# A change to a kernel

A Trainium2 kernel in Tile. Each change is traced through the code before it is run; then its result is given, and at the end why.

## The inputs

From the reference program:

~~~python
D_MODEL = 1024
BATCH = 1
SEQ = 1024
DEPTH = 1
DEC_BATCH = 1
DEC_SEQ = 32
PAST_LEN = 512
CHUNK = 64
N_META = 16
Q_BLOCK = 128
SB_HEADS = 8
SB_HEAD_DIM = 64
SB_WIDTH = SB_HEADS * SB_HEAD_DIM
HG_HEADS = 4
HG_HEAD_DIM = 128
HG_WIDTH = HG_HEADS * HG_HEAD_DIM
D_FF = 2816
EPS = 1e-6
IN_SPLITS = [SB_WIDTH, SB_WIDTH, SB_WIDTH, HG_WIDTH, HG_WIDTH, HG_WIDTH, HG_WIDTH, D_MODEL, D_MODEL]
N_IN = sum(IN_SPLITS)
kernel_name = 'streaming_stickbreak_hgrn2_macaron'
_drawn_inputs = setup_inputs
def setup_inputs(seed: int = 0) -> dict:
    key = jax.random.key(seed)
    ks = jax.random.split(key, 32)
    nrm = lambda k, s, sc: jax.random.normal(k, s, jnp.float32) * sc
    gain = lambda k, s: 1.0 + 0.02 * jax.random.normal(k, s, jnp.float32)
    L_cache = N_META + PAST_LEN
    return {
        'x_prompt': nrm(ks[0], (BATCH, SEQ, D_MODEL), 1.0),
        'x_sample': nrm(ks[1], (DEC_BATCH, DEC_SEQ, D_MODEL), 1.0),
        'cache_sb_k': nrm(ks[2], (DEPTH, DEC_BATCH, L_cache, SB_HEADS, SB_HEAD_DIM), 1.0),
        'cache_sb_v': nrm(ks[3], (DEPTH, DEC_BATCH, L_cache, SB_HEADS, SB_HEAD_DIM), 1.0),
        'state_hgrn': nrm(ks[4], (DEPTH, DEC_BATCH, HG_HEADS, HG_HEAD_DIM, HG_HEAD_DIM), 0.5),
        'meta_tokens': nrm(ks[5], (N_META, D_MODEL), 1.0),
        'ffn1_norm': gain(ks[6], (DEPTH, D_MODEL)),
        'ffn1_w_gate': nrm(ks[7], (DEPTH, D_MODEL, D_FF), D_MODEL ** -0.5),
        'ffn1_w_up': nrm(ks[8], (DEPTH, D_MODEL, D_FF), D_MODEL ** -0.5),
        'ffn1_w_down': nrm(ks[9], (DEPTH, D_FF, D_MODEL), D_FF ** -0.5),
        'mix_norm': gain(ks[10], (DEPTH, D_MODEL)),
        'w_in': nrm(ks[11], (DEPTH, D_MODEL, N_IN), D_MODEL ** -0.5),
        'b_gate': nrm(ks[12], (DEPTH, 2 * D_MODEL), 0.02),
        'hg_lb_logits': nrm(ks[13], (DEPTH + 1, HG_WIDTH), 0.1),
        'hg_out_norm': gain(ks[14], (DEPTH, HG_WIDTH)),
        'w_branch_a': nrm(ks[15], (DEPTH, SB_WIDTH, D_MODEL), SB_WIDTH ** -0.5),
        'w_branch_b': nrm(ks[16], (DEPTH, HG_WIDTH, D_MODEL), HG_WIDTH ** -0.5),
        'w_out': nrm(ks[17], (DEPTH, D_MODEL, D_MODEL), D_MODEL ** -0.5),
        'ffn2_norm': gain(ks[18], (DEPTH, D_MODEL)),
        'ffn2_w_gate': nrm(ks[19], (DEPTH, D_MODEL, D_FF), D_MODEL ** -0.5),
        'ffn2_w_up': nrm(ks[20], (DEPTH, D_MODEL, D_FF), D_MODEL ** -0.5),
        'ffn2_w_down': nrm(ks[21], (DEPTH, D_FF, D_MODEL), D_FF ** -0.5),
        'final_norm': gain(ks[22], (D_MODEL,)),
    }
def setup_inputs(seed=0):
    import zlib
    import numpy as np
    out = dict(_drawn_inputs(seed))
    spreads = {}
    factors = {'ffn1_norm': 5.47,
     'b_gate': 22.554,
     'hg_out_norm': 64.0,
     'ffn2_norm': 8.0,
     'final_norm': 7.965,
     'cache_sb_k': 8.0,
     'cache_sb_v': 6.738}
    for name, (base, spread) in spreads.items():
        noise = np.random.default_rng([zlib.crc32(name.encode()), seed]).standard_normal(out[name].shape)
        drawn = base * np.exp(spread * noise) if base else spread * noise
        out[name] = __import__('jax').numpy.asarray(drawn.astype(out[name].dtype))
    for name, factor in factors.items():
        out[name] = (out[name] * factor).astype(out[name].dtype)
    return out
~~~

## The kernel

This version passes the check below. Parts that the changes do not touch are left out, as marked.

~~~python
from contextlib import ExitStack
import numpy as np
import concourse.bass as bass
import concourse.tile as tile
from concourse import mybir
from concourse._compat import with_exitstack
F32 = mybir.dt.float32
F32R = mybir.dt.float32r
BF16 = mybir.dt.bfloat16
AF = mybir.ActivationFunctionType
ALU = mybir.AluOpType
AX = mybir.AxisListType
P = 128
D = 1024
KC = D // P
N_META = 16
SEQ = 1024
NS = 32
T = N_META + SEQ + NS
SAMP0 = N_META + SEQ
TT = ((0, 400), (400, 384), (784, 288))
TD = ((16, 384), (400, 384), (784, 288))
TW = 400
# ... lines 24 to 30 stand in the diff
HD = 64
HG = 4
L_CACHE = 528
EPS = 1e-6
NEG = -1.0e30
COL_QA, COL_KA, COL_VA, COL_ZF, COL_IH, COL_QH, COL_G, COL_GA, COL_GB = (
    0, 512, 1024, 1536, 2048, 2560, 3072, 3584, 4608)
BL = 32
GW = 384
LEVELS = (64, 32, 16, 8, 4, 2, 1)
NF = len(LEVELS) - 1
def _constants():
    ident = np.eye(P, dtype=np.float32)
# ... lines 44 to 49 left out
    for L in LEVELS[2:]:
        same = (s[:, None] // (2 * L)) == (s[None, :] // (2 * L))
        left = (s[:, None] // L) % 2 == 0
        right = (s[None, :] // L) % 2 == 1
        masks.append((same & left & right).astype(np.float32))
    masks.append(np.eye(BL, dtype=np.float32))
# ... lines 56 to 58 left out
C_ID, C_ON, C_CA, C_SM, C_HG, C_END = 0, 128, 256, 384, 416, 416 + NF * BL
BANKS = {"mm": 2, "z": 4, "tr": 1, "o": 1}
def rev(ap):
    last = ap.ap[-1]
# ... lines 63 to 65 left out
def tile_encoder_step(ctx, tc, x_prompt, x_sample, cache_k, cache_v, state_hgrn, meta_tokens,
# ... lines 67 to 71 left out
    V, A, G = nc.vector, nc.scalar, nc.gpsimd
    class InOrder:
        on, last = False, None
        def queue(self, made):
            if self.on:
                if self.last is not None:
                    tc.add_manual_dep(made.ins, self.last.name, order, reason="order")
                self.last = made.ins
            return made
        def matmul(self, *args, **more):
            return self.queue(nc.tensor.matmul(*args, **more))
        def transpose(self, *args, **more):
            return self.queue(nc.tensor.transpose(*args, **more))
    PE = InOrder()
    table = {"set": None, "used": []}
    order = mybir.DependencyInfo(mybir.DependencyClass.NoSync, mybir.DependencyReason.DATA)
    def functions(name):
        load = A.preload_act_table_set(name).ins
        for i in table["used"]:
            tc.add_manual_dep(load, i.name, order, reason="table")
        table["set"], table["used"], table["name"] = load, [], name
    def act(out, in_, func, **more):
        i = A.activation(out, in_, func, **more).ins
        tc.add_manual_dep(i, table["set"].name, order, reason="table")
# ... lines 96 to 109 stand in the diff
    ident = cst[:, C_ID:C_ID + P]
    causal = cst2[:, :P]
    smask = cst2[:, C_SM - C_CA:C_SM - C_CA + NS]
    hmask = cst2[:, C_HG - C_CA:C_HG - C_CA + NF * BL]
    ones = cst[:, C_ON:C_ON + P]
    gains = base.tile([P, 3, KC], F32, name="gains")
    nc.gpsimd.dma_start(gains[:, 0, :], ffn1_norm[0].rearrange("(k p) -> p k", p=P))
    identb = base.tile([P, P], BF16, name="identb")
    causalb = base.tile([P, P], BF16, name="causalb")
    epsb = base.tile([P, 1], F32, name="epsb")
    V.memset(epsb, EPS)
    oneb = base.tile([P, 1], F32, name="oneb")
    V.memset(oneb, 1.0)
    functions("natural_log_exp_and_others")
    class Wide:
        def __init__(self, tag, dt):
            self.tiles = [base.tile([P, KC, max(n, SLOTS[j] * QW // 2)], dt, tag=f"{tag}{j}", name=f"{tag}{j}")
                          for j, (_, n) in enumerate(TT)]
        def __getitem__(self, key):
            p, k, s = key
            for tile_, (t0, n) in zip(self.tiles, TT):
# ... lines 131 to 133 left out
    big = Wide
    def weights(parts, own=None):
        raw = wp.tile([P, D], F32, tag="raw", name="raw", bufs=2)
        n = 0
        for src, k in parts:
            m = src.shape[-1]
            dst = raw[:, n:n + k * m]
            if k > 1:
                nc.sync.dma_start(dst.rearrange("p (k m) -> p k m", k=k),
                                  src.rearrange("(k p) m -> p k m", p=P))
            else:
                nc.sync.dma_start(dst, src)
            n += k * m
        if own is None:
            hi = wp.tile([P, D], F32R, tag="whi", name="whi")
            lo = wp.tile([P, D], F32R, tag="wlo", name="wlo")
        else:
            hi, lo = own()
        A.activation(hi, raw, AF.Copy)
        V.tensor_tensor(lo, raw, hi.bitcast(F32), op=ALU.subtract)
        return hi, lo
    mark = [None]
    def products(ps, n, terms):
        last = len(terms) - 1
        for j, (wh, wl, xh, xl) in enumerate(terms):
            PE.matmul(ps[:, :n], wh, xh, start=(j == 0), stop=False)
            PE.matmul(ps[:, :n], wh, xl, start=False, stop=False)
            mark[0] = PE.matmul(ps[:, :n], wl, xh, start=False, stop=(j == last)).ins
    def ktile(w, k):
        return w[:, k * P:(k + 1) * P]
    def split(dst_h, dst_l, src):
        A.activation(dst_h, src, AF.Copy)
        V.tensor_tensor(dst_l, src, dst_h.bitcast(F32), op=ALU.subtract)
    width = [TW]
    homes = {"junk": ("ms", 1), "diag": ("ys", 1)}
    def temp(pool, tag, bufs=2):
        tag, bufs = homes.get(tag, (tag, bufs))
        return pool.tile([P, width[0]], F32, tag=tag, name=f"t_{tag}", bufs=bufs)
    def normalise(pool, srcs, xh, xl, j, R, t0, n):
        s = slice(t0, t0 + n)
        for k in range(KC):
            g = gains[:, j, k:k + 1]
            A.activation(xh[:, k, s], srcs[k], AF.Copy, scale=g)
            V.scalar_tensor_tensor(xl[:, k, s], srcs[k], g, xh[:, k, s].bitcast(F32),
                                   op0=ALU.mult, op1=ALU.subtract)
        tots = []
        for first, last, eng in ((0, 5, G), (5, KC, V)):
            tot = temp(pool, "tot")
            A.activation(tot[:, :n], srcs[first], AF.Square)
            for k in range(first + 1, last):
                sq = temp(pool, "sq")
                A.activation(sq[:, :n], srcs[k], AF.Square)
                eng.tensor_tensor(tot[:, :n], tot[:, :n], sq[:, :n], op=ALU.add)
            tots.append(tot)
        def finish():
            ps = bank(rotate=True)
            PE.matmul(ps[:, :n], ones, tots[0][:, :n], start=True, stop=False)
            PE.matmul(ps[:, :n], ones, tots[1][:, :n], start=False, stop=True)
            scale_rows(pool, ps, R, t0, n)
        waiting.append(finish)
    waiting = []
    def finish_one():
        while waiting:
            waiting.pop(0)()
    def scale_rows(pool, ps, R, t0, n, eng=G):
        s = slice(t0, t0 + n)
        ms = pool.tile([P, width[0]], F32, tag="ms", name="ms", bufs=1)[:, :n]
        y = pool.tile([P, width[0]], F32, tag="ys", name="ys", bufs=1)[:, :n]
        A.activation(ms, ps[:, :n], AF.Identity, scale=1.0 / D, bias=epsb)
        act(y, ms, AF.Ln)
        act(y, y, AF.Exp, scale=-0.5)
        eng.tensor_tensor(ms, ms, y, op=ALU.mult)
        eng.tensor_tensor(ms, ms, y, op=ALU.mult)
        eng.tensor_scalar(ms, ms, -0.5, 1.5, op0=ALU.mult, op1=ALU.add)
        eng.tensor_tensor(R[:, s], y, ms, op=ALU.mult)
    def chunks(acc, t0, n):
        return [acc[:, k, t0:t0 + n] for k in range(KC)]
    def silu(out, in_):
        if table["name"] != "silu_and_others":
            functions("silu_and_others")
        act(out, in_, AF.Silu)
    x1_dram = dram.tile([P, KC, T], F32, name="x1_dram")
# ... lines 216 to 222 stand in the diff
    def constants():
        nc.sync.dma_start(cst2, const[:, C_CA:])
        for j, g in ((1, mix_norm), (2, ffn2_norm)):
            nc.sync.dma_start(gains[:, j, :], g[0].rearrange("(k p) -> p k", p=P))
        nc.sync.dma_start(bg, b_gate[0].rearrange("(k p) -> p k", p=P))
        nc.sync.dma_start(hgn, hg_out_norm[0].rearrange("(k p) -> p k", p=P))
        for l in range(2):
            nc.sync.dma_start(lg[:, l, :], hg_lb_logits[l].rearrange("(k p) -> p k", p=P))
    def slots(tag, j, dt, n=None, qw=QW):
        n = SLOTS[j] if n is None else n
        return base.tile([P, n, 4, qw], dt, tag=f"{tag}{j}", name=f"{tag}{j}s")
    def product(ps, w, x, first):
        wh, wl = w
        xh, xl = x
        n = xh.shape[-1]
        for k in range(4):
            for j, (a, b) in enumerate(((wh, xh), (wh, xl), (wl, xh))):
# ... lines 240 to 256 stand in the diff
            qw, where = self.qw, self.where
            gw = self.ahead.pop(c) if c in self.ahead else self.block(self.w_gate, c)
            uw = self.block(self.w_up, c)
            g = self.tile("g", [P, T])
            for q in range(4):
                before(q)
                b, th = divmod(q, 2)
                pss = []
                for wh, wl in (gw, uw):
                    ps = bank(rotate=True)
                    for kh in range(2):
                        ks = slice(kh * 512, (kh + 1) * 512)
                        product(ps, (wh[:, ks], wl[:, ks]), self.B[kh, th, b], kh == 0)
                    pss.append(ps)
# ... lines 271 to 277 stand in the diff
            h = wp.tile([P, D], F32R, tag="whi", name="whi")
            l = wp.tile([P, D], F32R, tag="wlo", name="wlo")
            split(h[:, :n], l[:, :n], raw)
            return [(h[:, x:x + 512], l[:, x:x + 512]) for x in range(0, n, 512)]
        def unit(self, w, i, gs, gate):
            qw, where, hilo, X = self.qw, self.where, self.hilo, self.X
            raws = []
            for x in range(2):
                raw = self.tile("raw2", [P, D]) if x else wp.tile([P, D], F32, tag="raw", name="raw", bufs=2)
                c = 2 * i + x
                nc.sync.dma_start(raw.rearrange("p (k m) -> p k m", k=KC),
                                  w[0][:, c * P:(c + 1) * P].rearrange("(k p) m -> p k m", p=P))
                raws.append(raw)
            a11, a12, a21, a22 = (r[:, x:x + 512] for r in raws for x in (0, 512))
            A11, A12 = hilo(raws[0], D)
            sa = self.tile("S", [P, D])
            s2, s1 = sa[:, :512], sa[:, 512:]
            V.tensor_tensor(s1, a21, a22, op=ALU.add)
            V.tensor_tensor(s2, s1, a11, op=ALU.subtract)
            S2, S1 = hilo(sa, D)
            sb = self.tile("S", [P, D])
            V.tensor_tensor(sb[:, :512], a11, a21, op=ALU.subtract)
            V.tensor_tensor(sb[:, 512:], a12, s2, op=ALU.subtract)
            S3, S4 = hilo(sb, D)
            A22, = hilo(a22, 512)
            def out(c, th, b, part, ps):
                to = where(gs[c], th, b)
                if gate:
                    if part is not None:
                        V.tensor_tensor(to, part, ps[:, :qw], op=ALU.add)
                    silu(to, ps[:, :qw] if part is None else to)
                else:
# ... lines 310 to 387 stand in the diff
        def extra(j, dt):
            return pool.tile([P, 4, QW], dt, tag=f"xe{j}", name=f"xe{j}", bufs=1)
        sources = ((meta_tokens, 0, N_META), (x_prompt[0], N_META, SEQ), (x_sample[0], SAMP0, NS))
        def load(dst, p0, t0, n):
            for src, c, r in sources:
                a, b = max(t0, c), min(t0 + n, c + r)
                if a < b:
                    nc.sync.dma_start(dst[p0 + a - t0:p0 + b - t0], src[a - c:b - c])
        ODD = QW - 2 * P
        odds = pool.tile([P, D], F32, tag="xe3", name="odds", bufs=1)
        G.memset(odds, 0.0)
        rows = []
        for q in range(4):
            for h in range(2):
                tag, n = (("g", 4), ("g", 4), ("raw2", 2), ("S", 2))[q]
                xt = pool.tile([P, D], F32, tag=tag, name="xt", bufs=n)
                load(xt, 0, q * QW + h * P, P)
                rows.append(xt)
            if q == 0:
                for x in range(4):
                    load(odds, 32 * x, x * QW + 2 * P, ODD)
        half = base.tile([P, 4], F32, name="half")
        V.memset(half, -0.5)
        R = base.tile([P, T], F32, tag="R", name="R")
        functions("silu_and_others")
        def scales(tiles):
# ... lines 414 to 416 left out
            for j, xt in enumerate(tiles):
                for h in range(2):
                    junk = temp(pool, "junk")
                    A.activation(junk.bitcast(BF16)[:, :512], xt[:, h * 512:(h + 1) * 512], AF.Square,
                                 accum_out=ss[:, h, j:j + 1])
            ms, y, r1 = ss[:, 0, :m], ss[:, 1, :m], ss[:, 2, :m]
# ... lines 423 to 446 left out
        last = [extra(j, F32) for j in range(2)]
        def value(kh, th, b):
            return last[b] if (kh, th) == (1, 0) else plain[b][:, {(0, 0): 0, (0, 1): 1, (1, 1): 2}[kh, th]]
        def columns(q):
            b, th = divmod(q, 2)
# ... lines 452 to 466 left out
        def sums(b):
# ... lines 468 to 481 left out
            if b == 0:
                X["T2", b] = extra(2, F32R), extra(3, F32R)
                X["T3", b] = free[:, 0], free[:, 1]
                X["spare"] = free[:, 2]
            else:
                X["T2", b] = free[:, 0], free[:, 1]
                X["T3", b] = free[:, 2], extra(1, F32R)
            split(*X["T2", b], t2)
            split(*X["T3", b], t3)
            return t4
        def columns_ahead(q):
            if q == 0:
                r = scales(rows[0:2] + [odds])
                found.append(r[2])
                spread(0, r[:2], found[0])
                columns(0)
            if q < 3:
                spread(q + 1, scales(rows[2 * q + 2:2 * q + 4]), found[0])
                columns(q + 1)
        found = []
        ff.plain(0, columns_ahead)
        t4s = [sums(b) for b in range(2)]
        ff.plain(1)
        constants()
        for b in range(2):
            X["T4", b] = B[0, 1, b]
# ... lines 508 to 525 stand in the diff
        def project(col, evac, tiles=TT):
            project_all([(col, evac)], tiles)
        def project_all(units, tiles=TT, rotate=False, between=None):
            ws = [weights([(w_in[0][:, col:col + P], KC)]) for col, _ in units]
            pending = []
            for t0, n in tiles:
                for (wh, wl), (_, evac) in zip(ws, units):
                    ps = bank("mm", rotate=rotate)
                    products(ps, n, [(ktile(wh, k), ktile(wl, k), xh[:, k, t0:t0 + n], xl[:, k, t0:t0 + n])
                                     for k in range(KC)])
                    if pending:
                        pending.pop()()
                    later = evac(ps, t0, n)
                    if later:
                        pending.append(later)
                    if between:
                        between()
            if pending:
                pending.pop()()
        raw_gates = []
        def zf_unit(h):
            def evac(ps, t0, n):
# ... lines 548 to 550 left out
                if not waiting:
# ... lines 552 to 557 left out
        PE.on = True
        project_all([zf_unit(h) for h in range(3)], TT, True, lambda: waiting and waiting.pop(0)())
        PE.on, PE.last = False, None
# ... lines 561 to 564 left out
    def gate_spec(pool, j):
        def evac(ps, t0, n):
            st = pool.tile([P, GW], F32, tag="gst", name="gst", bufs=2)
# ... lines 568 to 570 left out
    units = list(range(16))
    fill = (1, 0, 1, 1, 0, 1, 1, 0, 1, 1, 1, 0)
    with tc.tile_pool(name="hg", bufs=1) as pool:
        def g_unit(h):
            def evac(ps, t0, n):
                st = pool.tile([P, GW], F32, tag="gst", name="gst", bufs=2)
# ... lines 577 to 766 left out
                    return pool.tile([P, P], F32, tag="S", name="S", bufs=4)
# ... lines 768 to 817 left out
    with tc.tile_pool(name="at", bufs=1) as pool:
# ... lines 819 to 836 left out
            left = pool.tile([P, 513], F32, tag="left", name="left", bufs=4)
# ... lines 838 to 851 left out
        def flip(at, rows, cols, tag="tr"):
# ... lines 853 to 866 left out
            def __init__(self, p, i, k0, k1, carry, group):
                self.p, self.i, self.k0, self.k1, self.carry, self.group = p, i, k0, k1, carry, group
                self.n = k1 - k0
                self.diag = k1 == P * (i + 1)
                self.cols = [(c, P) for c in range(0, self.n, P)]
# ... lines 872 to 909 left out
            def __init__(self, p, k0, k1, carry, group):
                self.p, self.k0, self.k1, self.carry, self.group = p, k0, k1, carry, group
                self.n = k1 - k0
                self.cols = [(c, min(P, self.n)) for c in range(0, self.n, P)]
# ... lines 914 to 943 left out
            def __init__(self, p, both):
                self.p, self.both = p, both
            def scores(self):
                p = self.p
                kc = pool.tile([P, 5, P], F32, tag="raw", name="kc", bufs=3)
# ... lines 949 to 998 left out
            def __init__(self, p, both):
                self.p, self.both = p, both
# ... lines 1001 to 1023 left out
            f = pool.tile([P, T], F32, tag="raw", name="raw", bufs=3)
# ... lines 1025 to 1107 left out
        first = stream(pair_units(0))
        for _ in range(9):
# ... lines 1110 to 1113 left out
        PE.on = True
# ... lines 1115 to 1140 left out
        PE.on = False
    oh, ol = big("xh", F32R), big("xl", F32R)
    for t0, n in TD:
        for k in range(KC):
            split(oh[:, k, t0:t0 + n], ol[:, k, t0:t0 + n], oab[:, k, t0:t0 + n])
    width[0] = GW
    with tc.tile_pool(name="f2", bufs=2) as pool:
        acc = big("acc", F32)
        for t0, n in TD:
            nc.sync.dma_start(acc[:, :, t0:t0 + n], x1_dram[:, :, t0:t0 + n])
        def merge(m):
            wh, wl = weights([(w_branch_a[0][:, m * P:(m + 1) * P], 4), (w_branch_b[0][:, m * P:(m + 1) * P], 4)])
            mh = pool.tile([P, T], F32R, tag="mh", name="mh", bufs=4)
            ml = pool.tile([P, T], F32R, tag="ml", name="ml", bufs=4)
            ga = pool.tile([P, T], F32, tag="ga", name="ga")
            gb = pool.tile([P, T], F32, tag="gb", name="gb")
            for j, g in ((m, ga), (8 + m, gb)):
                nc.sync.dma_start(g[:, N_META:], gate_dram[j, :, N_META:])
                act(g[:, N_META:], g[:, N_META:], AF.Sigmoid, bias=bg[:, j:j + 1])
            for t0, n in TD:
                s = slice(t0, t0 + n)
                for k0, g in ((0, ga), (4, gb)):
                    ps = bank(rotate=True)
                    products(ps, n, [(ktile(wh, k), ktile(wl, k), oh[:, k, s], ol[:, k, s])
                                     for k in range(k0, k0 + 4)])
                    V.tensor_tensor(g[:, s], ps[:, :n], g[:, s], op=ALU.mult)
                G.tensor_tensor(ga[:, s], ga[:, s], gb[:, s], op=ALU.add)
# ... lines 1168 to 1177 stand in the diff
                tot = temp(pool, "tot")
                A.activation(tot[:, :n], acc[:, first, t0:t0 + n], AF.Square)
                for k in range(first + 1, last):
                    sq = temp(pool, "sq")
                    A.activation(sq[:, :n], acc[:, k, t0:t0 + n], AF.Square)
                    eng.tensor_tensor(tot[:, :n], tot[:, :n], sq[:, :n], op=ALU.add)
                tots.append(tot)
            def finish():
                ps = bank(rotate=True)
# ... lines 1187 to 1190 left out
            waiting.append(finish)
        def kept():
            hi, lo = ([slots(tag, j, F32R, None, QW2) for j in range(3)] for tag in ("xh", "xl"))
            B.update({key: (hi[x // 3][:, x % 3], lo[x // 3][:, x % 3]) for x, key in enumerate(PLACES)})
        def pieces(q):
            a, e = N_META + q * QW2, N_META + (q + 1) * QW2
            return [(max(a, t0) - a, max(a, t0), min(e, t0 + n) - max(a, t0)) for t0, n in TD
                    if max(a, t0) < min(e, t0 + n)]
        def operands(t0, n):
            for q in range(4):
                for c, t, w in pieces(q):
                    if not t0 <= t < t0 + n:
                        continue
                    b, th = divmod(q, 2)
# ... lines 1205 to 1211 left out
        def sums(b):
            def f32s(tag):
                return ff.tile(tag, [P, 4, QW2])
            def less(out, kh, th, other, oh=None):
                cuts = sorted({x for q in (2 * b, 2 * b + 1) for c, _, w in pieces(q) for x in (c, c + w)})
                def at(kh, th, c, w):
                    t = N_META + (2 * b + th) * QW2 + c
                    return acc[:, 4 * kh:4 * kh + 4, t:t + w]
# ... lines 1220 to 1223 left out
                return pool.tile([P, 4, QW2], F32R, tag="mh", name="xe", bufs=4)
# ... lines 1225 to 1253 left out
        def out_block(cs, mids, last):
            ws = [weights([(w_out[0][c * P:(c + 1) * P, :], 1)], ff.spare if x == 2 else None) for x, c in enumerate(cs)]
# ... lines 1256 to 1261 left out
            if last:
                ff.ahead[0] = ff.block(ffn2_w_gate, 0)
                for t0, n in TD:
                    for m in range(KC):
# ... lines 1266 to 1268 left out
                        if m == 2:
                            finish_one()
                    squares(t0, n)
            else:
                for m in range(KC):
                    for t0, n in TD:
                        one(m, t0, n)
        mids = {}
        for m in range(KC):
            mids[m] = merge(m)
            if m in (2, 4):
                out_block((m - 2, m - 1), [mids.pop(m - 2), mids.pop(m - 1)], False)
            if m == 6:
                out_block((4,), [mids.pop(4)], False)
        functions("natural_log_exp_and_others")
        kept()
        PE.on = True
        out_block((5, 6, 7), [mids.pop(m) for m in range(5, KC)], True)
        ff.plain(0, after=lambda q: finish_one())
        PE.on, PE.last = False, None
        t4s = [sums(b) for b in range(2)]
        ff.plain(1)
        for b in range(2):
            X["T4", b] = B[0, 1, b]
# ... lines 1293 to 1319 stand in the diff
                V.tensor_tensor(rs[:r], ss[:r, 0:1], ss[:r, 1:2], op=ALU.add)
                act(rs[:r], rs[:r], AF.Sqrt, scale=1.0 / D, bias=epsb[:r])
                V.reciprocal(rs[:r], rs[:r])
                for hf in range(2):
                    cs = slice(hf * 512, (hf + 1) * 512)
                    V.scalar_tensor_tensor(yt[:r, cs], pss[hf][:r], rs[:r], gfin[:r, cs],
                                           op0=ALU.mult, op1=ALU.mult)
                if j < 8:
# ... lines 1328 to 1336 stand in the diff
        "ffn2_norm", "ffn2_w_gate", "ffn2_w_up", "ffn2_w_down", "final_norm"]
_OUTS = [(1, SEQ, D), (1, NS, D), (1, 1, N_META + SEQ, SB_HEADS, HD), (1, 1, N_META + SEQ, SB_HEADS, HD),
         (1, 1, HG, P, P), (1, 1, NS, SB_HEADS, HD), (1, 1, NS, SB_HEADS, HD), (1, 1, HG, P, P)]
def kernel(**inputs):
    import concourse.bacc as _bacc
    from concourse.bass_utils import run_bass_kernel_spmd as _run
    nc = _bacc.Bacc("TRN2", target_bir_lowering=False, num_devices=1)
    arrays, args = {}, []
    for name in _INS + ["const"]:
        a = _constants() if name == "const" else np.ascontiguousarray(inputs[name])
        arrays[f"in_{name}_dram"] = a
        args.append(nc.dram_tensor(f"in_{name}_dram", a.shape, mybir.dt.from_np(a.dtype), kind="ExternalInput").ap())
    for i, shape in enumerate(_OUTS):
        args.append(nc.dram_tensor(f"out_{i}_dram", shape, F32, kind="ExternalOutput").ap())
# ... lines 1351 to 1353 left out
    return tuple(r.results[0][f"out_{i}_dram"] for i in range(len(_OUTS)))
~~~

## The check

Each version is built for the chip and then run in the instruction-level simulator with its race detector on. The run must end, and the outputs must be finite and agree with the reference within bounds. A version can fail by a data race, a semaphore race, a deadlock, NaN or inf, wrong values, a read of memory that it has not written, or a refusal by the build. The simulator fills memory that was never written with NaN and refuses most reads of bytes that still belong to an earlier tile. Tile gives a tile its slot at its first write; tiles of one tag take their slots in the order in which the code first writes them, while other ready work may be reordered; a deadlock over slots is found when the kernel is built. The race detector takes semaphore waits and drains, with what follows from them, as order. Queue order serves between TensorE's matmuls and transposes, except in the row-tile case below; on another engine it does not order a compute instruction's write after an earlier compute instruction's read, whatever the distance. It also counts as data races, when nothing orders them, two engines on one PSUM bank and 32-partition quadrant, reads included; two matmuls from different row tiles of one tiling mode into one bank and quadrant; and two Pool instructions in which different Q7 cores both read or both write the same 16 partitions, the cores being counted from each operand's start partition. A wait on an engine's compute instruction covers its earlier compute instructions. Most reads of SBUF or PSUM bytes last written under another tensor's name are refused, padding included.

## Change 1, to the kernel above

~~~diff
--- before.py
+++ after.py
@@ -24,7 +24,8 @@
 QW = T // 4
 QW2 = (T - N_META) // 4
 SLOTS = (3, 3, 2)
-PLACES = ((0, 0, 0), (0, 0, 1), (1, 0, 0), (1, 0, 1), (1, 1, 0), (1, 1, 1), (0, 1, 0), (0, 1, 1))
+PLACES = ((0, 0, 0), (1, 0, 0), (1, 1, 0), (0, 1, 0), (0, 0, 1), (1, 0, 1), (1, 1, 1), (0, 1, 1))
+NAMES = ("B11", "T3", "B21", "T2", "T4", "T1", "B22")
 D_FF = 2816
 FC = D_FF // P
 SB_HEADS = 8
@@ -96,14 +97,23 @@
         table["used"].append(i)
     base = ctx.enter_context(tc.tile_pool(name="base", bufs=1))
     wp = ctx.enter_context(tc.tile_pool(name="wp", bufs=3))
-    psum = ctx.enter_context(tc.tile_pool(name="psum", bufs=2, space=bass.MemoryType.PSUM))
+    banks = {}
+    def psum(kind):
+        if "pool" in banks:
+            banks.pop("pool").__exit__(None, None, None)
+        if kind is not None:
+            banks["pool"] = tc.tile_pool(name=kind, bufs=1, space=bass.MemoryType.PSUM)
+            banks["of"] = banks["pool"].__enter__()
     dram = ctx.enter_context(tc.tile_pool(name="dram", bufs=1, space=bass.MemoryType.DRAM))
+    psum("singles")
     rot = [0]
     def bank(tag=None, rotate=False):
         if rotate:
             tag = ("mm", "z", "mm", "z", "tr", "z", "o", "z")[rot[0] % 8]
             rot[0] += 1
-        return psum.tile([P, 512], F32, tag=tag, name=f"ps_{tag}", bufs=BANKS[tag])
+        return banks["of"].tile([P, 512], F32, tag=tag, name=f"ps_{tag}", bufs=BANKS[tag])
+    def two_banks(tag):
+        return banks["of"].tile([P, 2, 512], F32, tag=tag, name=tag, bufs=2 if tag == "pu" else 1)
     cst = base.tile([P, C_CA], F32, name="cst")
     nc.sync.dma_start(cst, const[:, :C_CA])
     cst2 = base.tile([P, C_END - C_CA], F32, name="cst2")
@@ -216,7 +226,7 @@
     gate_dram = dram.tile([16, P, T], F32, name="gate_dram")
     x0_dram = dram.tile([P, KC, T], F32, name="x0_dram")
     x2_dram = dram.tile([P, KC, T], F32, name="x2_dram")
-    mid_dram = dram.tile([FC, P, T], F32, name="mid_dram")
+    mid_dram = [dram.tile([FC // 2, P, 7, 4, qw], F32, name=f"mid{j}_dram") for j, qw in enumerate((QW, QW2))]
     bg = base.tile([P, 16], F32, name="bg")
     hgn = base.tile([P, HG], F32, name="hgn")
     lg = base.tile([P, 2, HG], F32, name="lg")
@@ -240,17 +250,44 @@
                 mark[0] = PE.matmul(ps[:, :n], ktile(a, k), b[:, k, :], start=(first and k == 0 and j == 0),
                                     stop=(k == 3 and j == 2), skip_group_check=True).ins
     class Seven:
-        def __init__(self, pool, t0, qw, w_gate, w_up, tags):
+        def __init__(self, pool, t0, qw, w_gate, w_up, mids, tags, homes):
             self.pool, self.t0, self.qw, self.w_gate, self.w_up, self.tags = pool, t0, qw, w_gate, w_up, tags
+            self.mids, self.homes = mids, homes
             self.B, self.X, self.ahead = {}, {}, {}
+            self.gs, self.later, self.groups = [], [], 0
         def tile(self, name, shape, dt=F32):
             tag, bufs = self.tags[name]
             return self.pool.tile(shape, dt, tag=tag, name=name, bufs=bufs)
         def where(self, g, th, b):
             c = self.t0 + (2 * b + th) * self.qw
             return g[:, c:c + self.qw]
-        def store(self, c, g):
-            nc.sync.dma_start(mid_dram[c, :, self.t0:], g[:, self.t0:])
+        def send(self, i, gs):
+            def part(c, th):
+                return gs[c][:, self.t0:].rearrange("p (b t n) -> p b t n", b=2, t=2)[:, :, th]
+            def away(name, v, left=None, right=None):
+                def work():
+                    if left is not None:
+                        V.tensor_tensor(v, left, right, op=ALU.subtract)
+                    x = NAMES.index(name)
+                    if x % 2:
+                        st = base.tile([P, 2, 2, self.qw], F32R, tag="R", name="st")
+                    else:
+                        st = self.pool.tile([P, 2, 2, self.qw], F32R, tag="st", name="st", bufs=1)
+                    split(st[:, 0], st[:, 1], v)
+                    nc.gpsimd.dma_start(self.mids[i, :, x], st.rearrange("p a b n -> p (a b) n").bitcast(F32))
+                self.later.append(work)
+            b11, b12, b21, b22 = (part(c, th) for c in range(2) for th in range(2))
+            away("B11", b11)
+            away("T1", b11, b12, b11)
+            away("B21", b21)
+            away("T3", b12, b22, b12)
+            away("B22", b22)
+            away("T2", b22, b22, b11)
+            away("T4", b21, b21, b22)
+        def tick(self):
+            self.groups += 1
+            if self.later and self.groups % 2:
+                self.later.pop(0)()
         def block(self, w, c):
             return weights([(w[0][:, c * P:(c + 1) * P], KC)])
         def plain(self, c, before=lambda q: None, after=lambda q: None):
@@ -271,7 +308,9 @@
                 after(q)
                 silu(where(g, th, b), pss[0][:, :qw])
                 V.tensor_tensor(where(g, th, b), pss[1][:, :qw], where(g, th, b), op=ALU.mult)
-            self.store(c, g)
+            self.gs.append(g)
+            if len(self.gs) == 2:
+                self.send(0, self.gs)
         def spare(self):
             return [self.tile("raw2", [P, D], F32R) for _ in range(2)]
         def hilo(self, raw, n):
@@ -310,78 +349,201 @@
                     if part is not None:
                         V.tensor_tensor(part, part, ps[:, :qw], op=ALU.add)
                     V.tensor_tensor(to, ps[:, :qw] if part is None else part, to, op=ALU.mult)
-            two = range(2)
-            parts = [self.tile("s", [P, 4, qw]) for b in two]
+            parts = [self.tile("s", [P, 4, qw]) for b in range(2)]
             x, y, z = {}, {}, {}
-            for b in two:
+            def first(b):
                 x[b] = bank(rotate=True)
                 product(x[b], A11, X["B11", b], True)
                 A.activation(parts[b][:, 0], x[b][:, :qw], AF.Copy)
-            for b in two:
+            def second(b):
                 z[b] = bank(rotate=True)
                 product(z[b], A12, X["B21", b], True)
                 out(0, 0, b, parts[b][:, 0], z[b])
-            for b in two:
+            def third(b):
                 product(x[b], S2, X["T2", b], False)
                 A.activation(parts[b][:, 1], x[b][:, :qw], AF.Copy)
-            for b in two:
+            def fourth(b):
                 y[b] = bank(rotate=True)
                 product(y[b], S1, X["T1", b], True)
                 A.activation(parts[b][:, 2], y[b][:, :qw], AF.Copy)
-            for b in two:
+            def fifth(b):
                 product(x[b], S3, X["T3", b], False)
                 out(1, 1, b, parts[b][:, 2], x[b])
-            for b in two:
+            def sixth(b):
                 product(y[b], S4, X["B22", b], False)
                 out(0, 1, b, parts[b][:, 1], y[b])
-            for b in two:
+            def seventh(b):
                 product(x[b], A22, X["T4", b], False)
                 out(1, 0, b, None, x[b])
+            steps = first, second, third, fourth, fifth, sixth, seventh
+            if i == FC // 2 - 1 and not gate:
+                for b in range(2):
+                    for step in steps:
+                        step(b)
+            else:
+                for step in steps:
+                    for b in range(2):
+                        step(b)
+                    self.tick()
         def rest(self):
             for i in range(1, FC // 2):
                 gs = [self.tile("g", [P, T]) for _ in range(2)]
                 self.unit(self.w_gate, i, gs, True)
                 self.unit(self.w_up, i, gs, False)
-                for x in range(2):
-                    self.store(2 * i + x, gs[x])
-        def down(self, w, tiles, acc, homes, final, after, between):
-            def mid(c):
-                raw = self.tile("g", [P, T])
-                nc.sync.dma_start(raw[:, self.t0:], mid_dram[c, :, self.t0:])
-                mh, ml = (self.pool.tile([P, T], F32R, tag=tag, name=f"mid_{tag}", bufs=n) for tag, n in homes[c % 4])
-                split(mh[:, self.t0:], ml[:, self.t0:], raw[:, self.t0:])
-                return mh, ml
-            pairs = {}
-            def prepare(i):
-                cs = (2 * i, 2 * i + 1)
-                ws = [weights([(w[0][c * P:(c + 1) * P, :], 1)], self.spare if c == FC - 1 else None) for c in cs]
-                pairs[i] = list(zip(ws, [mid(c) for c in cs]))
-            def multiply(i, t0, n):
-                s = slice(t0, t0 + n)
-                for m in range(KC):
-                    ps = bank(rotate=True)
-                    products(ps, n, [(ktile(wh, m), ktile(wl, m), mh[:, s], ml[:, s])
-                                     for (wh, wl), (mh, ml) in pairs[i]])
-                    V.scalar_tensor_tensor(acc[:, m, s], ps[:, :n], 0.5, acc[:, m, s], op0=ALU.mult, op1=ALU.add)
-            last = FC // 2 - 1
-            for i in range(last - 1):
-                prepare(i)
-                for t in tiles:
-                    multiply(i, *t)
-            prepare(last - 1)
-            prepare(last)
+                while self.later:
+                    self.later.pop(0)()
+                self.send(i, gs)
+        def home(self, i):
+            j = i % 3
+            tiles = [slots(tag, j, F32R, None, self.qw) for tag in ("xh", "xl")]
+            for tag, n in self.homes[j]:
+                tiles.append(self.pool.tile([P, 1, 4, self.qw], F32R, tag=tag, name=f"u_{tag}", bufs=n))
+            places = []
+            for t in tiles:
+                x, n = len(places), t.shape[1]
+                nc.sync.dma_start(t.bitcast(F32), self.mids[i, :, x:x + n])
+                places += [t[:, y] for y in range(n)]
+            return dict(zip(NAMES, places))
+        def lanes(self, w, which, own=None):
+            raw = wp.tile([P, D], F32, tag="raw", name="raw", bufs=2)
+            r = raw.rearrange("p (l k h m) -> p l k h m", l=2, k=2, h=2)
+            (k, m), (k1, m1) = which
+            if m == m1:
+                nc.sync.dma_start(raw.rearrange("p (x m) -> p x m", x=4),
+                                  w[0][2 * k * P:(2 * k + 4) * P, m * 256:(m + 1) * 256]
+                                  .rearrange("(x p) m -> p x m", p=P))
+            else:
+                for l, (k, m) in enumerate(which):
+                    nc.sync.dma_start(raw[:, l * 512:(l + 1) * 512].rearrange("p (x m) -> p x m", x=2),
+                                      w[0][2 * k * P:(2 * k + 2) * P, m * 256:(m + 1) * 256]
+                                      .rearrange("(x p) m -> p x m", p=P))
+            a11, a12, a21, a22 = (r[:, :, k, h] for h in range(2) for k in range(2))
+            ah, al = own if own else [self.tile("g", [P, 3, 2, P], F32R) for _ in range(2)]
+            split(ah[:, 0], al[:, 0], a11)
+            split(ah[:, 1], al[:, 1], a12)
+            split(ah[:, 2], al[:, 2], a22)
+            s = self.tile("S", [P, 4, 2, P])
+            V.tensor_tensor(s[:, 2], a21, a22, op=ALU.add)
+            V.tensor_tensor(s[:, 1], s[:, 2], a11, op=ALU.subtract)
+            V.tensor_tensor(s[:, 0], a11, a21, op=ALU.subtract)
+            V.tensor_tensor(s[:, 3], a12, s[:, 1], op=ALU.subtract)
+            sh = wp.tile([P, 4, 2, P], F32R, tag="whi", name="whi")
+            sl = wp.tile([P, 4, 2, P], F32R, tag="wlo", name="wlo")
+            split(sh, sl, s)
+            out = {name: (ah[:, x], al[:, x]) for x, name in enumerate(("A11", "A12", "A22"))}
+            out.update({name: (sh[:, x], sl[:, x]) for x, name in enumerate(("S3", "S2", "S1", "S4"))})
+            return out
+        def down(self, w, resid, final, after, between):
+            qw, last = self.qw, FC // 2 - 1
+            accs = [slots("acc", j, F32, None, qw) for j in range(3)]
+            self.acc = acc = [accs[m // 3][:, m % 3] for m in range(KC)]
+            begun = set()
+            class Job:
+                def __init__(job, W, units, mp, b=None):
+                    job.W, job.units, job.mp, job.b = W, units, mp, b
+                def tile(job, tag):
+                    return two_banks(tag) if job.b is None else bank("o" if tag == "pf" else "z")
+                def at(job, ps):
+                    return ps[:, :, :qw] if job.b is None else ps[:, :qw]
+                def product(job, ps, a, x, first):
+                    for b in range(2) if job.b is None else (job.b,):
+                        to = ps[:, b, :qw] if job.b is None else ps[:, :qw]
+                        for u, (unit, lane) in enumerate(job.units):
+                            (wh, wl), v = job.W[a], unit[x]
+                            for j, (p, q) in enumerate(((wh, b), (wh, 2 + b), (wl, b))):
+                                mark[0] = PE.matmul(to, p[:, lane], v[:, q], start=(first and u == 0 and j == 0),
+                                                    stop=(u == len(job.units) - 1 and j == 2),
+                                                    skip_group_check=True).ins
+                def out(job, mh, th, ps):
+                    m = 2 * job.mp + mh
+                    if job.b is None:
+                        to = acc[m].rearrange("p (b t) n -> p b t n", b=2)[:, :, th]
+                    else:
+                        to = acc[m][:, 2 * job.b + th]
+                    if (m, th) in begun:
+                        V.scalar_tensor_tensor(to, job.at(ps), 0.5, to, op0=ALU.mult, op1=ALU.add)
+                    else:
+                        begun.add((m, th))
+                        A.activation(to, job.at(ps), AF.Copy, scale=0.5)
+                def p1(job):
+                    job.v = job.tile("pv")
+                    job.product(job.v, "A11", "B11", True)
+                    job.u = job.tile("pu")
+                    A.activation(job.at(job.u), job.at(job.v), AF.Copy)
+                def p2(job):
+                    job.f = job.tile("pf")
+                    job.product(job.f, "S3", "T3", True)
+                    job.out(1, 1, job.f)
+                def p3(job):
+                    job.product(job.v, "A12", "B21", False)
+                    job.out(0, 0, job.v)
+                def p4(job):
+                    job.product(job.u, "S2", "T2", False)
+                    job.out(1, 0, job.u)
+                def p5(job):
+                    job.product(job.f, "A22", "T4", False)
+                    job.out(1, 0, job.f)
+                def p6(job):
+                    job.product(job.u, "S1", "T1", False)
+                    job.out(1, 1, job.u)
+                def p7(job):
+                    job.product(job.u, "S4", "B22", False)
+                    job.out(0, 1, job.u)
+            def run(jobs):
+                before = None
+                for job in jobs:
+                    job.p1()
+                    if before:
+                        before.p6()
+                    job.p2()
+                    job.p3()
+                    if before:
+                        before.p7()
+                    job.p4()
+                    job.p5()
+                    before = job
+                before.p6()
+                before.p7()
+            units = {}
+            def add_residual(m):
+                r = self.tile("s", [P, 4, qw])
+                nc.sync.dma_start(r.rearrange("p q n -> p (q n)"), resid[:, m, self.t0:])
+                V.tensor_tensor(acc[m], acc[m], r, op=ALU.add)
+            def steps():
+                units[0] = self.home(0)
+                W = self.lanes(w, ((0, 2), (0, 3)))
+                while self.later:
+                    self.later.pop(0)()
+                units[1] = self.home(1)
+                for l in range(2):
+                    yield Job(W, [(units[0], l)], 2 + l)
+                for s in range(1, last):
+                    for mp in ((0, 1) if s % 2 else (2, 3)):
+                        if mp % 2 == 0:
+                            units[s + 1] = self.home(s + 1)
+                        W = self.lanes(w, ((s - 1, mp), (s, mp)))
+                        if mp % 2 and s > 1:
+                            add_residual((s - 2) // 2 + (4 if s % 2 else 0))
+                        yield Job(W, [(units[s - 1], 0), (units[s], 1)], mp)
+            psum("pairs")
+            PE.on = True
+            run(steps())
+            psum("singles")
+            Ws = [self.lanes(w, ((last - 1, mp), (last, mp))) for mp in (2, 3)]
+            Ws.append(self.lanes(w, ((last, 0), (last, 1)),
+                                 [self.tile("raw2", [P, 3, 2, P], F32R) for _ in range(2)]))
             functions(final)
-            PE.on = True
-            for i, x in ((last - 1, 0), (last - 1, 1), (last, 0), (last - 1, 2), (last, 1), (last, 2)):
-                multiply(i, *tiles[x])
-                if i == last:
-                    after(*tiles[x])
-                elif x == 2:
-                    between()
+            for b in range(2):
+                jobs = [Job(Ws[x], [(units[last - 1], 0), (units[last], 1)], 2 + x, b) for x in range(2)]
+                jobs += [Job(Ws[2], [(units[last], l)], l, b) for l in range(2)]
+                run(jobs)
+                after(b)
+            between()
             PE.on, PE.last = False, None
     with tc.tile_pool(name="f1", bufs=2) as pool:
-        ff = Seven(pool, 0, QW, ffn1_w_gate, ffn1_w_up,
-                   dict(g=("g", 4), s=("s", 2), S=("S", 2), raw2=("raw2", 2)))
+        ff = Seven(pool, 0, QW, ffn1_w_gate, ffn1_w_up, mid_dram[0],
+                   dict(g=("g", 4), s=("s", 2), S=("S", 2), raw2=("raw2", 2)),
+                   ((("xe2", 1),), (("xe3", 1),), (("xe0", 1), ("xe1", 1), ("st", 1))))
         B, X = ff.B, ff.X
         def f32s(tag, bufs=2):
             return pool.tile([P, 4, QW], F32, tag=tag, name=tag, bufs=bufs)
@@ -508,18 +670,18 @@
             split(*X["T4", b], t4s[b])
             X["B11", b], X["B21", b], X["B22", b] = B[0, 0, b], B[1, 0, b], B[1, 1, b]
         ff.rest()
-        acc = big("acc", F32)
-        for t0, n in TT:
-            nc.sync.dma_start(acc[:, :, t0:t0 + n], x0_dram[:, :, t0:t0 + n])
-        xh1, xl1 = big("xh", F32R), big("xl", F32R)
-        R1 = base.tile([P, T], F32, tag="R", name="R")
-        homes.update(tot=("tot", 2), sq=("g", 4))
-        def after1(t0, n):
-            nc.sync.dma_start(x1_dram[:, :, t0:t0 + n], acc[:, :, t0:t0 + n])
-            normalise(pool, chunks(acc, t0, n), xh1, xl1, 1, R1, t0, n)
-        ff.down(ffn1_w_down, TT, acc, ((("xe2", 1), ("xe3", 1)), (("S", 2), ("S", 2)),
-                                       (("xe0", 1), ("xe1", 1)), (("s", 2), ("s", 2))),
-                "natural_log_exp_and_others", after1, finish_one)
+        fed = {}
+        homes.update(tot=("s", 2), sq=("S", 2))
+        def after1(b):
+            if not fed:
+                fed.update(xh=big("xh", F32R), xl=big("xl", F32R), R=base.tile([P, T], F32, tag="R", name="R"))
+            flat = [a.rearrange("p q n -> p (q n)") for a in ff.acc]
+            for t0, n in TT[1:] if b else TT[:1]:
+                for m in range(KC):
+                    nc.sync.dma_start(x1_dram[:, m, t0:t0 + n], flat[m][:, t0:t0 + n])
+                normalise(pool, [a[:, t0:t0 + n] for a in flat], fed["xh"], fed["xl"], 1, fed["R"], t0, n)
+        ff.down(ffn1_w_down, x0_dram, "natural_log_exp_and_others", after1, lambda: waiting.pop(0)())
+        xh1, xl1, R1 = fed["xh"], fed["xl"], fed["R"]
         homes.clear()
         oab = big("acc", F32)
         xh, xl, R = xh1, xl1, R1
@@ -1168,10 +1330,11 @@
                 split(mh[:, s], ml[:, s], ga[:, s])
             return mh, ml
         R2 = base.tile([P, T], F32, tag="R", name="R")
-        ff = Seven(pool, N_META, QW2, ffn2_w_gate, ffn2_w_up,
-                   dict(g=("ml", 4), s=("ga", 2), S=("gb", 2), raw2=("raw2", 2)))
+        ff = Seven(pool, N_META, QW2, ffn2_w_gate, ffn2_w_up, mid_dram[1],
+                   dict(g=("ml", 4), s=("ga", 2), S=("gb", 2), raw2=("raw2", 2)),
+                   ((("mh", 4),), (("mh", 4),), (("mh", 4), ("mh", 4), ("st", 1))))
         B, X = ff.B, ff.X
-        homes.update(tot=("ga", 2), sq=("gb", 2))
+        homes.update(tot=("ga", 2), sq=("gb", 2), junk=("ms", 1))
         def squares(t0, n):
             tots = []
             for first, last, eng in ((0, 4, G), (4, KC, V)):
@@ -1293,27 +1456,29 @@
             split(*X["T4", b], t4s[b])
             X["B11", b], X["B21", b], X["B22", b] = B[0, 0, b], B[1, 0, b], B[1, 1, b]
         ff.rest()
-        acc = big("acc", F32)
-        for t0, n in TD:
-            nc.sync.dma_start(acc[:, :, t0:t0 + n], x2_dram[:, :, t0:t0 + n])
-        gfin = base.tile([P, D], F32, tag="R", name="gfin")
-        nc.sync.dma_start(gfin, final_norm[None, :].to_broadcast([P, D]))
-        ready = [0]
-        def after2(t0, n):
+        ready, found = [0], []
+        def after2(half):
+            if not found:
+                gfin = base.tile([P, D], F32, tag="R", name="gfin")
+                nc.sync.dma_start(gfin, final_norm[None, :].to_broadcast([P, D]))
+                found.append(gfin)
+            gfin = found[0]
+            acc = [a.rearrange("p q n -> p (q n)") for a in ff.acc]
             while ready[0] < 9:
                 j = ready[0]
                 c0, r = (N_META + j * P, P) if j < 8 else (SAMP0, NS)
-                if c0 + r > t0 + n:
+                if c0 + r > N_META + (half + 1) * 2 * QW2:
                     break
                 ready[0] += 1
-                yt = pool.tile([P, D], F32, tag="ml", name="yt", bufs=4)
+                yt = pool.tile([P, D], F32, tag="mh", name="yt", bufs=4)
                 ss = pool.tile([P, 2], F32, tag="ss", name="ss")
                 junk = temp(pool, "junk").bitcast(BF16)[:, :512]
                 pss = []
                 for hf in range(2):
-                    ps = bank(rotate=True)
+                    ps = bank(("mm", "mm", "tr")[rot[0] % 3])
+                    rot[0] += 1
                     for k in range(4):
-                        PE.transpose(ps[:r, k * P:(k + 1) * P], acc[:, 4 * hf + k, c0:c0 + r], ident)
+                        PE.transpose(ps[:r, k * P:(k + 1) * P], acc[4 * hf + k][:, c0 - N_META:c0 - N_META + r], ident)
                     A.activation(junk[:r], ps[:r], AF.Square, accum_out=ss[:r, hf:hf + 1])
                     pss.append(ps)
                 rs = pool.tile([P, 1], F32, tag="rs", name="rs")
@@ -1328,9 +1493,8 @@
                     nc.sync.dma_start(y_prompt[0, j * P:(j + 1) * P, :], yt)
                 else:
                     nc.sync.dma_start(y_sample[0], yt[:NS])
-        ff.down(ffn2_w_down, TD, acc, ((("mh", 4), ("mh", 4)), (("gb", 2), ("gb", 2)),
-                                       (("mh", 4), ("mh", 4)), (("ga", 2), ("ga", 2))),
-                "sqrt_and_others", after2, lambda: None)
+        ff.down(ffn2_w_down, x2_dram, "sqrt_and_others", after2, lambda: None)
+    psum(None)
 _INS = ["x_prompt", "x_sample", "cache_sb_k", "cache_sb_v", "state_hgrn", "meta_tokens",
         "ffn1_norm", "ffn1_w_gate", "ffn1_w_up", "ffn1_w_down", "mix_norm", "w_in", "b_gate",
         "hg_lb_logits", "hg_out_norm", "w_branch_a", "w_branch_b", "w_out",
~~~

### Trace

1. Hunks in order.
 - PLACES is reordered, and NAMES is added (seven operand names).
 - The single PSUM pool becomes `psum(kind)`, which closes one pool and opens another. `two_banks` gives [P,2,512] tiles, with tag pu bufs 2 and others 1.
 - `mid_dram` becomes two tensors [11, P, 7, 4, qw].
 - `Seven` gains `send`, `tick`, `home`, `lanes` and a new `down`. Staging tiles use tags "R" (base, bufs 1) and "st" (pool, bufs 1).
 - `unit` becomes step functions; the last up unit runs b by b.
 - Callers: ffn1 homes xe2, xe3, (xe0, xe1, st); after1 takes b; ffn2 homes mh; after2 takes half; yt moves to tag mh; `psum(None)` at the end.

2. Sizes. T = 1072, QW = 268, QW2 = 264. SLOTS = (3,3,2). Wide tiles are KC*max(n, SLOTS*QW//2) = 8*max(400,402) = 3216 words for j=0, 8*402 = 3216 for j=1, and 8*288 = 2304 for j=2. Slot tiles [P,3,4,268] take 3216 words, and [P,2,4,268] take 2144.
 In `home(i)`, j = i%3 gives 3+3+1 = 7 places for j=0 and j=1. For j=2 it gives 2+2+3 = 7. These match NAMES. In ffn1 xe tiles are [P,4,QW] = 1072 words, equal to the [P,1,4,QW] unit tile. The odds tile [P,D] on xe3 is smaller.

3. New staging sizes. `st` is [P,2,2,qw] = 1072 words, but home j=2 uses tag "st" for [P,1,4,qw], the same 1072 words. Tag "R" holds T = 1072 words. No growth except the new st tag: 4288 bytes in f1, and in f2 4224. Removed from f1: tot ("tot",2), which now lives on s (1072 words against 400). Old tot took 2*1600 = 3200 bytes, so f1 grows by about 1 KiB net if no other tot user remains. In f2, tag ss and rs are unchanged, and junk already maps to ms. The total cannot be formed, since many tiles are left out.

4. PSUM banks. "singles" holds mm 2 + z 4 + tr 1 + o 1 = 8 banks. "pairs" holds pv 2, pf 2, pu 2*2 = 4, total 8. A [P,2,512] fp32 tile is two banks, and each matmul writes `ps[:, b, :qw]` inside one bank. The pools are never open together: `psum("pairs")` pops singles first. Is ExitStack order a concern? The PSUM pool was entered outside ctx and base/wp/dram were entered through ctx; f1 is entered after. Exiting a PSUM pool while f1 SBUF pool is open is out of stack order across memory spaces. The passing code shows no such exit; whether the pool stack is per space is not printed, and this is builder behaviour. Separate spaces make separate stacks plausible.

5. Does `bank` reference a live pool? `banks["of"]` is reassigned at each open. Tiles still held across the switch: `later` and `waiting` hold closures; `finish` allocates its bank at call. In ffn1 `waiting` is filled in after1, which runs under singles. At ffn2, `squares` pushes finish, drained by `after=finish_one` at plain(0). Closes.

6. `send` dataflow. `part(c, th)` slices gs[c][:, t0:], with T-t0 = 4*qw for both (1072; 1056), so the rearrange "(b t n)" works, giving [P,2,qw] at columns (2b+th)*qw as in `where`. In-place order: b11 = part(0,0), b12 = part(0,1), b21 = part(1,0), b22 = part(1,1).
 - B11 sent.
 - T1: b12 = b12-b11.
 - B21 sent.
 - T3: b12 = b22-b12 = B22-B12+B11.
 - B22 sent.
 - T2: b22 = b22-b11 = B22-B11.
 The Strassen–Winograd operands in `unit` use S1 = a21+a22, S2 = S1-a11, S3 = a11-a21, S4 = a12-S2. Winograd needs T1 = B12-B11, T2 = B22-T1, T3 = B22-B12, T4 = T2-B21. The names T2 and T3 here are exchanged in value?

7. Continue. S2 pairs with T2 in Winograd as S2*T2 with T2 = B22-B12+B11; S3 pairs with T3 = B22-B12. In `send`, T3: `away("T3", b12, b22, b12)` acts on b12 already holding T1, so it gives B22-T1 = B22-B12+B11, the Winograd T2. T2: b22-b11 = B22-B11. T4: b21-b22 with b22 = B22-B11 gives B21-B22+B11. Here th is the column half (tokens) and c the row half, but `part` order is b11=(c0,th0), b12=(c0,th1). B22-B11 is not a Winograd quantity, so is a different labelling in play?

8. The labelling in `lanes`: r has index (l, k, h), and `a11, a12, a21, a22 = (r[:, :, k, h] for h in range(2) for k in range(2))`. So a11 = W[k0,h0], a12 = W[k1,h0], a21 = W[k0,h1], a22 = W[k1,h1], where k is the contraction half and h the output half. This is A = Wᵀ, correct. Products in `down`: p1 A11·B11; p2 S3·T3; p3 A12·B21; p4 S2·T2; p5 A22·T4; p6 S1·T1; p7 S4·B22.
 Outputs: (0,0) = A11B11 + A12B21, correct. u starts as P1 by the copy, then +S2T2 gives U2, which goes to (1,0); f = S3T3 goes to (1,1), then f += A22T4 goes to (1,0); u += S1T1 goes to (1,1); u += S4B22 goes to (0,1).
 So C10 = P1+S2T2+S3T3+A22T4; C11 = P1+S2T2+S3T3+S1T1; C01 = P1+S2T2+S1T1+S4B22. That is Winograd, with T2 = B22-B12+B11, T3 = B22-B12 and T4 signed as B21-T2.

9. Check C10 with the standard: C21 = A11B11+S2T2+S3T3 - A22(T2-B21), so T4 = B21-T2 here. The `send` values: T3 = B22-B12+B11 and T2 = B22-B11. Against the needed T2 = B22-B12+B11 the order of queue must be rechecked: the work closures run in sequence and V.tensor_tensor writes `v` in place. Arguments once more: `away("T1", b11, b12, b11)` has v = b11, left = b12, right = b11. Step 6 misread v: T1 overwrites b11 with B12-B11. `away("T3", b12, b22, b12)`: b12 = B22-B12, correct. `away("T2", b22, b22, b11)`: b22 = B22-T1 = B22-B12+B11, correct, after B22 was sent. `away("T4", b21, b21, b22)`: B21-T2, correct. Steps 6 and 7 are corrected; B11 and B21 are sent before being overwritten.

10. NAMES against `send` order: x = index, B11 0, T3 1, B21 2, T2 3, T4 4, T1 5, B22 6. Even x uses "st", odd uses R: T3, T2, T1 on R; B11, B21, T4, B22 on st. Send sequence B11 st, T1 R, B21 st, T3 R, B22 st, T2 R, T4 st: strict alternation. Mid layout `mids[i,:,x]` is [P,4,qw], and the source is "(a b) n", a = hi/lo, b; `product` reads q = b for hi and 2+b for lo. Matches.

11. DMA dtype: F32R st bitcast to F32, destination F32; in `home`, `t.bitcast(F32)` receives F32. No cast. A 4-D destination [P,n,4,qw] and source [P,n,4,qw] agree. Matmul then reads t as F32R with bytes written through its own bitcast; values were already rounded by `split`. Closes.

12. Tag R lifetime. In ffn1 the base "R" tile of the first norm is `base.tile(..., tag="R", name="R")` in f1 setup; plain(1) then calls `send`, whose T1 allocates R on the second `later` work, which runs at `tick` inside `rest`. R's readers sit in the setup (left out), emitted before. In ffn2, R2 = base.tile tag R is written by `finish`, after out_block, read by operands before `rest`. Then st on R. gfin on R is allocated at after2(0), after all `later` ran. In after1 R is allocated likewise. Each new R tile waits for the old tile's DMA; first-write order follows code. Closes.

13. Count of ticks. A unit ticks 7 times; two units give 14, with groups odd on 7, so 7 pops per pair. For i=10, gate ticks 7 and the last up unit never ticks. `groups` after nine pairs is 126, so gate pops at 127,129,131,133 = 4; the while empties the rest, then send(10) appends seven, popped in `steps` after home(0) and lanes. During i=1, plain's send(0) pops seven.

14. Tag g slots: "g" bufs 4. The pair gs for i+1 is first written while the previous pair's `later` is still in flight: pairs hold two of four, so i+1 takes the other two, and i+2 waits for the pair i, whose work popped during i+1. In `steps`, `lanes` for s=0 takes two g tiles ([P,3,2,P] = 768 words ≤ 1072): slots of pair 9, already sent. Then pair 10 is drained. The next lanes reuses pair 10's slots, after its work was emitted. Good.

15. Slots for `home`: home(0) takes xh0, xl0 (B[...] hi/lo) and xe2. PLACES order now places B11 b0, B21 b0, B22 b0 in j=0; (0,1,0),(0,0,1),(1,0,1) in j=1; (1,1,1),(0,1,1) in j=2. The last up unit runs b=0 first, freeing j=0 early. X T2,0 is xe2, xe3 in ffn1: home(0) xe2 is freed after b=0's third. But B[0,1,0] (T4 for b 0) is in j=1, not read by home(0). home(0) emitted after the unit, so there is no cyclic wait: its DMA waits for reads already emitted, with PE.on off or in code order.
 home(0) reads mids[0], long sent. home(1) uses xh1, xl1, xe3. home(2) uses xh2, xl2, xe0, xe1, st; st's last T4 DMA for pair 10 precedes it, since `later` drains before. home(3) on j=0 is requested while s=2: jobs of s=1 used units[0], units[1]. s=2, mp 2: units[3] allocates over units[0]. Is units[0] still to be read?

16. Run the loop. s=1, mp 0,1: mp 0 calls home(2); lanes ((0,mp),(1,mp)) reads units[0], units[1]. s=2, mp 2,3: units[3] overwrites units[0]; jobs use units[1], units[2]. units[0] for mp 2,3 was done by the first two single jobs (l=0,1). units[1] for mp 0,1 was done at s=1; for mp 2,3 at s=2. s=3 does units[2],units[3] with mp 0,1. So each unit gets four mp once. But run() delays job's p6,p7 by one: at s=2's first yield, home(3) is emitted before the generator yields, while the s=1 mp=1 job's p6 and p7 still read units[0] T1 and B22. Those are emitted after home(3) writes that slot?

17. Trace it. `for job in jobs`: after job J (s=1, mp1) completes p1–p5, the loop requests the next; the generator runs home(3), issuing DMA tiles on xh0 etc. whose old tile units[0] is still to be read by J.p6 (unit[x] with T1 at place 5, B22 at 6). Places for j=0: xh0 holds 0,1,2 (B11,T3,B21), xl0 holds 3,4,5 (T2,T4,T1), xe2 holds 6 (B22). xl0 and xe2 would be written by home(3) before the reads in program order. Tile's release of the old tile depends on all its accessors, and the slot is given at first write. Release instructions are generated afterwards over the whole trace, so the new tile's DMA waits for J.p7. Does anything before J.p7 wait for that DMA? In program order: home(3) on the sync queue, then lanes' weight DMA on the same sync queue, then new job p1, then J.p6. New job p1 needs lanes(s=2), whose raw load is `nc.sync.dma_start(raw…)`, issued after home(3)'s stalled DMAs in that queue.

18. Is this a cycle? PE.on is set, so PE order is p1(new), J.p6, p2(new), p3(new), J.p7. p1(new) needs W, which needs the raw DMA. Home(3)'s xl0 DMA needs J.p6, and its xe2 DMA needs J.p7, both behind p1(new) by the manual edges. If the sync queue must issue the xl0 DMA before the raw DMA, there is a cycle. But Tile's scheduler orders by readiness; other ready work may be reordered, and the raw DMA is not ready-blocked by home(3), as raw is another tag. The heap can issue raw's load while home(3)'s DMA lacks a slot. The stated first-write rule concerns only tiles of one tag: xh0, xl0, xe2 differ from raw, g, S, whi. So no slot cycle by tag: raw (2 bufs) waits for earlier lanes; the g pair waits for J-1's last A11/A12/A22 reads (p5), whi bufs 3.

19. Check those. Each lanes takes two g of four, so lanes(new) needs J-1's g; J-1's p5 is done. whi bufs 3: S-names read to p7 of J-1, in J's body; fine. The S tag (2) is local. Does p1(new) use units[s]? At s=2 it uses units[1], units[2], loaded earlier; units[3] is first used at s=3. In f2, homes mh (bufs 4) hold j=0:1, j=1:1, j=2:2, cycling in order: units 0,1,2,2,3 take slots in rotation, and unit 3's mh needs a freed slot: unit 0's, after J.p7. Same shape. Same-tag order at home(4): waits unit 1; fine.

20. Ends. s=9 mp 0,1: home(10) at j=1 replaces unit 7, whose last use is s=8. units 8, 9, 10 live: j 2,0,1. The remainder: units 9 for mp 2,3 with 10, and 10 for mp 0,1. Total correct. In the tail, lanes thrice: two on g (four slots), one on raw2. S tiles: three whi slots. All live through both b's: fits whi bufs 3. g: two lanes need four g, freed when run() finished. Good.

21. Residual: add_residual at odd mp, s>1: m = (s-2)//2 + (4 if odd). s=2→0, 4→1, 6→2, 8→3; s=3→4, 5→5, 7→6, 9→7. All eight. Is acc[0] begun at s=2? mp 0 (m 0,1) ran at s=1, with mp 0's p6, p7 emitted at s=1 mp 1; yes. s=3: m=4 is mp 2, s=0. For m=2 (mp=1), ok. s=2 m=0 rows exist by p3,p7. acc covers all th. Resid `[:, m, t0:]` width 4*qw. Good; the in-place read follows writes.

22. `begun` first-write: (1,1) via p2, then p6 adds; (1,0) via p4; (0,1) p7; (0,0) p3. `run` order p2,p3,p4 precede adds. V reads two PSUM inputs nowhere. `A.activation(job.at(u), job.at(v))` seeds PSUM u with a copy, then p4 with first=False accumulates only where has_written is set. Bits on u's banks: pool "pairs" pu banks need every column < qw set. `unit` used `x[b]` without ACT seeding, since there product first=True wrote them.

23. Test this. pu occupies four banks of the eight, previously used by singles. The bit is per column and quadrant; M=128, so all quadrants. A `first_mm` clears the whole bank and then sets only its output columns (0..n-1). Last matmul with start=True in each bank by `unit`/`plain` covers columns 0:268 (ffn1) or 0:264 (ffn2), equal to qw. So bits on 0:qw are set, provided each bank's last start was of n ≥ qw, which holds: mm, z, tr, o all rotate through `bank(rotate=True)` in `rest`, each product with n = qw. The Trainium skill's PSUM page says a matmul without `first_mm` accumulates onto engine-written data where the bit is set. Within pairs, no start=True touches pu, so bits persist. The simulator follows them.

24. In the tail, singles: pu maps to "z" (4 banks), pv also "z", pf to "o". pv's product start=True sets 0:qw. z slots alternate v,u,v,u; banks previously pairs or z, all last written at 0:qw: with n = qw. Bits stay set. After2's transposes for half 0 use mm and tr, not z: fp32 transposes start a bank there with 512 columns, never z or o. But in ffn1 after1 pushes finish with `bank(rotate=True)` onto mm/z: run when? `waiting` pops only in `between()` after both b, then in project_all. So z bits stay at qw columns through the tail. This explains after2's choice of tags.

25. PSUM slots in run: pv bufs 1, p1(new) writes pv after old p3's read and u copy; pu 2 for before and job; pf 1: p2(new) after old p5's out. z tail: v, u of job and u of before = 3 of 4. "o" 1 bank. No cycle; u copy waits on p1 and on a free slot.

26. Tail after(0) in ffn1: big("xh") takes all three xh tiles, while units 9 (j=0) and 10 (j=1) are still needed by b=1. TT[:1] writes the xh0 tile via normalise, over unit 9's xh0 slot, which b=1 still reads. Waits only, as nothing in b=1 depends on the xh write. ACT order: normalise's ACT writes are emitted before b=1's ACT copies; the scheduler may reorder, since they are not tag-linked. Yet after(0)'s tots use s and S tags, free; R free. The ACT scheduler takes ready work, so b=1's u copy overtakes. acc columns 0:400 for TT[0]: half 0 of b covers 0:536. Good.

27. after2(0): c0+r ≤ 16+528=544: j=0..3 end at 528. acc index c0-16 valid. Half 1: the rest to 1072. yt on mh (bufs 4): unit 9 (j=0) and 10 (j=1) hold one mh each, unit 8's two free: yt 0 and 1 proceed, 2 and 3 wait on b=1's reads. Those yts hold pss in mm (2) and tr (1): PE.on queues the transposes before b=1's matmuls. j=0..3 need 8 banks from mm/tr; freed by V's scalar_tensor_tensor writing yt, so j=2's yt waits for unit 9/10 mh release, which needs b=1's p7, and PE order puts j=3's transposes (needing banks from j=2) before b=1.

28. Test that possible cycle exactly. mh slots: units 0,1 one each, unit 2 two, unit 3, 4 one each, 5 two, 6, 7, 8 two, 9, 10. Live at the tail: 9 and 10 = 2 slots; unit 8's two were released with s=9's mp 1 p5 and p6, before the singles. So two are free. j=0 → slot A, j=1 → slot B, j=2 → first freed among all: yt j=0 is released once its y_prompt DMA completes. A free-pool allocator takes slot A when yt 0's DMA ends, with no dependence on b=1. The rule stated orders first writes within a tag but does not tie slots to rotation; the Tile pages describe allocation from a free pool. So j=2 and j=3 proceed. Closes, on the free pool.

29. Race remainder: send uses gpsimd DMA of SBUF, with Tile's waits. `rs`/`half` untouched. `lanes` with m == m1: which ((k,m),(k1,m1)) and k1 = k+1: rows 2kP..(2k+4)P, "x" = (l,k), each 256 columns = (h,m). Correct. The last ((10,0),(10,1)) goes to the else branch, as does ((0,2),(0,3)). Loop rebinding of k, m is harmless.

30. Weighing. Algebra, slot lifetimes and bits close. The riskiest access is the seeding of `pu` by ACT with no start, closed by `product(..., True)` over the same qw columns in every bank beforehand; next is home(3) ahead of J.p6, closed by separate tags for raw. Residual risk sits in the PSUM pool swap and in scheduler deadlock. A pass is forecast.

Verdict before the run: it passes the check (chance of passing: 66 in 100).

### Result

The version passed the check. It also gave the right result on a Trainium2 chip.

## Why change 1 passed

A near version read memory that it had not written, or went out of bounds:

~~~text
RuntimeError: Attempt to read data for sbuf tensor R_8262 (id: 665) accessed memory that's potentially conflicting with
  - st_5784 (line 273, id: 487)
~~~

From that version to this one (the hunks that bear on the fault; 2 others are left out):

~~~diff
--- before.py
+++ after.py
@@ -539,5 +539,5 @@
                 run(jobs)
                 after(b)
-                between()
+            between()
             PE.on, PE.last = False, None
     with tc.tile_pool(name="f1", bufs=2) as pool:
@@ -681,5 +681,5 @@
                     nc.sync.dma_start(x1_dram[:, m, t0:t0 + n], flat[m][:, t0:t0 + n])
                 normalise(pool, [a[:, t0:t0 + n] for a in flat], fed["xh"], fed["xl"], 1, fed["R"], t0, n)
-        ff.down(ffn1_w_down, x0_dram, "natural_log_exp_and_others", after1, lambda: None)
+        ff.down(ffn1_w_down, x0_dram, "natural_log_exp_and_others", after1, lambda: waiting.pop(0)())
         xh1, xl1, R1 = fed["xh"], fed["xl"], fed["R"]
         homes.clear()
~~~

The place most easily broken is the R scale that the new `after1` leaves unwritten. `base.tile(..., tag="R", name="R")` reuses the slot that held the `st` staging tiles, and only `finish`, through `scale_rows`, writes it. `after1` queues three finishes: one for `TT[:1]` and two for `TT[1:]`. The passing version calls `between()` once, after both halves, with `lambda: waiting.pop(0)()`. So R for columns 0 to 399 is issued and two finishes remain when `project_all` starts. The kernel before the change also left two: its `finish_one` drained the first tile's finish before the other two were queued.

The near version passed `lambda: None`, so all three finishes were still waiting. In `project_all` each `evac` precedes the `between()` that pops one finish. Its message names a read of `R_8262` whose bytes still belong to `st_5784`, so R was read before a finish had written it. Which `evac` read it is not printed; the zf unit's is likely.

The deciding rule, from the check and the message, is that most reads of bytes last written under another tensor's name are refused.

The trace in hindsight. The forecast was right. Steps 8, 9 and 22 to 24 carried the algebra and the PSUM bits. Step 24 noted when `waiting` pops, but no step asked whether R is written before `project_all` reads it.

- Step 3: "junk already maps to ms" is false for f2; `homes.clear()` runs after the first `down`, and the change itself adds `junk=("ms", 1)` there.
- Steps 5 and 12: "drained by `after=finish_one` at plain(0)" and "after out_block" are false; `if m == 2:` calls `finish_one()` inside the last `out_block`, so only the third tile's finish is left for `plain(0)`.
- Step 24: "with 512 columns" is false; there are four transposes of 128 columns each. "onto mm/z" omits tr and o from the rotation.

Step 28 rested on slots being taken from a free pool, and step 4 on unseen builder behaviour; the result shows only that neither brought a deadlock or a refusal in this build. Step 12 also leaned on left-out lines.

To carry over. When a change moves deferred work that writes a reused slot, count the closures still queued at the first consumer and compare with the old code. Check that the closure writing each part of the tile is issued before its first read.
